# A change to a kernel

A Trainium2 kernel in Tile for eight cores. Each change is traced through the code before it is run; then its result is given, and at the end why.

## The reference

~~~python
import jax, jax.numpy as jnp
from jax import lax
import numpy as np
D_MODEL = 1024
BATCH = 1
SEQ = 1024
DEPTH = 1
DEC_BATCH = 1
DEC_SEQ = 512
PAST_LEN = 128
MIX_WIDTH = D_MODEL
HEAD_DIM = 64
D_FOURIER = MIX_WIDTH // 2
D_LRU = MIX_WIDTH - D_FOURIER
N_FOURIER_HEADS = D_FOURIER // HEAD_DIM
N_LRU_HEADS = D_LRU // HEAD_DIM
D_IN = D_FOURIER + 2 * D_LRU
CONV_WIDTH = 4
CONV_PAD_LEFT = 2
CONV_PAD_RIGHT = CONV_WIDTH - 1 - CONV_PAD_LEFT
LRU_C = 8.0
D_FF = 4 * D_MODEL
N_MOD = 6
EPS = 1e-6
kernel_name = "hybrid_fnet_rglru_adaln_encoder"
def rms_norm(x, g):
    xf = x.astype(jnp.float32)
    y = xf * lax.rsqrt(jnp.mean(xf * xf, axis=-1, keepdims=True) + EPS)
    return (y * g.astype(jnp.float32)).astype(x.dtype)
def fourier_mixer(u, w_f):
    b, s, _ = u.shape
    uh = u.reshape(b, s, N_FOURIER_HEADS, HEAD_DIM).astype(jnp.float32)
    f = jnp.fft.fft2(uh, axes=(1, 3), norm="ortho").real.astype(u.dtype)
    y = jnp.einsum("bshd,hde->bshe", f, w_f)
    return y.reshape(b, s, D_FOURIER)
def centred_depthwise_conv(u, w, bias):
    s = u.shape[1]
    up = jnp.pad(u, ((0, 0), (CONV_PAD_LEFT, CONV_PAD_RIGHT), (0, 0)))
    out = bias
    for k in range(CONV_WIDTH):
        out = out + up[:, k:k + s, :] * w[k]
    return out
def _lru_combine(e1, e2):
    a1, b1 = e1
    a2, b2 = e2
    return a1 * a2, a2 * b1 + b2
def rglru_direction(x, w_r, b_r, w_i, b_i, lam, reverse):
    b, s, _ = x.shape
    xh = x.reshape(b, s, N_LRU_HEADS, HEAD_DIM)
    r = jax.nn.sigmoid(jnp.einsum("bshd,hde->bshe", xh, w_r) + b_r).reshape(b, s, D_LRU)
    i = jax.nn.sigmoid(jnp.einsum("bshd,hde->bshe", xh, w_i) + b_i).reshape(b, s, D_LRU)
    log_a = -LRU_C * r * jax.nn.softplus(-lam)
    a = jnp.exp(log_a)
    mult = jnp.sqrt(jnp.maximum(-jnp.expm1(2.0 * log_a), 0.0))
    bx = mult * (i * x)
    _, h = lax.associative_scan(_lru_combine, (a, bx), axis=1, reverse=reverse)
    return h
def bidirectional_rglru(u, w_rg, b_rg, w_ig, b_ig, lam):
    uf = u.astype(jnp.float32)
    w_rg = w_rg.astype(jnp.float32); b_rg = b_rg.astype(jnp.float32)
    w_ig = w_ig.astype(jnp.float32); b_ig = b_ig.astype(jnp.float32)
    lam = lam.astype(jnp.float32)
    h_fwd = rglru_direction(uf, w_rg[0], b_rg[0], w_ig[0], b_ig[0], lam[0], reverse=False)
    h_bwd = rglru_direction(uf, w_rg[1], b_rg[1], w_ig[1], b_ig[1], lam[1], reverse=True)
    return (h_fwd + h_bwd).astype(u.dtype)
def encoder_layer(x, c, g_mix, g_mlp, w_mod, b_mod, w_in, w_fourier, conv_w, conv_b,
                  w_rgate, b_rgate, w_igate, b_igate, lru_lambda, w_out, w_ff1, w_ff2):
    mod = jax.nn.silu(c.astype(jnp.float32)) @ w_mod.astype(jnp.float32) + b_mod.astype(jnp.float32)
    mod = mod.astype(x.dtype)[:, None, :]
    shift1, scale1, gate1, shift2, scale2, gate2 = jnp.split(mod, N_MOD, axis=-1)
    h = rms_norm(x, g_mix) * (1.0 + scale1) + shift1
    z = h @ w_in
    u_f = z[..., :D_FOURIER]
    u_r = z[..., D_FOURIER:D_FOURIER + D_LRU]
    u_g = z[..., D_FOURIER + D_LRU:]
    y_f = fourier_mixer(u_f, w_fourier)
    u_c = centred_depthwise_conv(u_r, conv_w, conv_b)
    y_r = bidirectional_rglru(u_c, w_rgate, b_rgate, w_igate, b_igate, lru_lambda) * jax.nn.gelu(u_g)
    mix = jnp.concatenate([y_f, y_r], axis=-1) @ w_out
    x = x + gate1 * mix
    h = rms_norm(x, g_mlp) * (1.0 + scale2) + shift2
    ff = jnp.square(jax.nn.relu(h @ w_ff1)) @ w_ff2
    return x + gate2 * ff
def trunk(x, c, g_mix, g_mlp, w_mod, b_mod, w_in, w_fourier, conv_w, conv_b,
          w_rgate, b_rgate, w_igate, b_igate, lru_lambda, w_out, w_ff1, w_ff2, g_final):
    for l in range(DEPTH):
        x = encoder_layer(x, c, g_mix[l], g_mlp[l], w_mod[l], b_mod[l], w_in[l], w_fourier[l],
                          conv_w[l], conv_b[l], w_rgate[l], b_rgate[l], w_igate[l], b_igate[l],
                          lru_lambda[l], w_out[l], w_ff1[l], w_ff2[l])
    return rms_norm(x, g_final)
def setup_float32(seed: int = 0) -> dict:
    key = jax.random.key(0)
    ks = jax.random.split(key, 24)
    f32 = jnp.float32
    nrm = lambda k, shape, scale: (jax.random.normal(k, shape, f32) * scale).astype(f32)
    a0 = jax.random.uniform(ks[18], (DEPTH, 2, D_LRU), f32, 0.9, 0.999)
    return {
        "x_prompt": nrm(ks[0], (BATCH, SEQ, D_MODEL), 1.0),
        "x_sample": nrm(ks[1], (DEC_BATCH, DEC_SEQ, D_MODEL), 1.0),
        "c_prompt": nrm(ks[2], (BATCH, D_MODEL), 1.0),
        "c_sample": nrm(ks[3], (DEC_BATCH, D_MODEL), 1.0),
        "g_mix": 1.0 + nrm(ks[4], (DEPTH, D_MODEL), 0.02),
        "g_mlp": 1.0 + nrm(ks[5], (DEPTH, D_MODEL), 0.02),
        "w_mod": nrm(ks[6], (DEPTH, D_MODEL, N_MOD * D_MODEL), 0.5 * D_MODEL ** -0.5),
        "b_mod": nrm(ks[7], (DEPTH, N_MOD * D_MODEL), 0.02),
        "w_in": nrm(ks[8], (DEPTH, D_MODEL, D_IN), D_MODEL ** -0.5),
        "w_fourier": nrm(ks[9], (DEPTH, N_FOURIER_HEADS, HEAD_DIM, HEAD_DIM), HEAD_DIM ** -0.5),
        "conv_w": nrm(ks[10], (DEPTH, CONV_WIDTH, D_LRU), 0.5),
        "conv_b": nrm(ks[11], (DEPTH, D_LRU), 0.02),
        "w_rgate": nrm(ks[12], (DEPTH, 2, N_LRU_HEADS, HEAD_DIM, HEAD_DIM), HEAD_DIM ** -0.5),
        "b_rgate": nrm(ks[13], (DEPTH, 2, N_LRU_HEADS, HEAD_DIM), 0.02),
        "w_igate": nrm(ks[14], (DEPTH, 2, N_LRU_HEADS, HEAD_DIM, HEAD_DIM), HEAD_DIM ** -0.5),
        "b_igate": nrm(ks[15], (DEPTH, 2, N_LRU_HEADS, HEAD_DIM), 0.02),
        "lru_lambda": jnp.log(a0) - jnp.log1p(-a0),
        "w_out": nrm(ks[16], (DEPTH, MIX_WIDTH, D_MODEL), MIX_WIDTH ** -0.5),
        "w_ff1": nrm(ks[17], (DEPTH, D_MODEL, D_FF), D_MODEL ** -0.5),
        "w_ff2": nrm(ks[19], (DEPTH, D_FF, D_MODEL), D_FF ** -0.5),
        "g_final": 1.0 + nrm(ks[20], (D_MODEL,), 0.02),
    }
def reference_float32(x_prompt, x_sample, c_prompt, c_sample, g_mix, g_mlp, w_mod, b_mod, w_in,
              w_fourier, conv_w, conv_b, w_rgate, b_rgate, w_igate, b_igate, lru_lambda,
              w_out, w_ff1, w_ff2, g_final):
    y_prompt = trunk(x_prompt, c_prompt, g_mix, g_mlp, w_mod, b_mod, w_in, w_fourier, conv_w,
                     conv_b, w_rgate, b_rgate, w_igate, b_igate, lru_lambda, w_out, w_ff1,
                     w_ff2, g_final)
    y_sample = trunk(x_sample, c_sample, g_mix, g_mlp, w_mod, b_mod, w_in, w_fourier, conv_w,
                     conv_b, w_rgate, b_rgate, w_igate, b_igate, lru_lambda, w_out, w_ff1,
                     w_ff2, g_final)
    return (y_prompt, y_sample)
_drawn_inputs = setup_float32
def setup_float32(seed=0):
    import zlib
    import numpy as np
    out = dict(_drawn_inputs(seed))
    spreads = {}
    factors = {'g_mix': 8.0,
     'g_mlp': 18.057,
     'conv_b': 3.863,
     'b_rgate': 23.038,
     'b_igate': 8.0,
     'g_final': 8.049}
    for name, (base, spread) in spreads.items():
        noise = np.random.default_rng([zlib.crc32(name.encode()), seed]).standard_normal(out[name].shape)
        drawn = base * np.exp(spread * noise) if base else spread * noise
        out[name] = __import__('jax').numpy.asarray(drawn.astype(out[name].dtype))
    for name, factor in factors.items():
        out[name] = (out[name] * factor).astype(out[name].dtype)
    return out
def setup_inputs():
    return {k: jnp.asarray(v).astype(jnp.bfloat16) for k, v in setup_float32(0).items()}
def reference(**inputs):
    out = reference_float32(**{k: v.astype(jnp.float32) for k, v in inputs.items()})
    return jax.tree.map(lambda v: v.astype(jnp.bfloat16), out)
~~~

## The kernel

This version passes the check below. Parts that the changes do not touch are left out, as marked.

~~~python
import numpy as np
import ml_dtypes
import concourse.bass as bass
from concourse import mybir
from concourse.masks import make_identity
from concourse.libnrt import PhysicalAddress, get_dma_mask_from_physical, logical_to_physical_core_id
ACT = mybir.ActivationFunctionType
ALU = mybir.AluOpType
BF = mybir.dt.bfloat16
F32 = mybir.dt.float32
EPS = 1e-6
AXES = ("core_a", "core_b", "hbm")
GROUPS = [list(range(8))]
RSQ = ACT.Sqrt
RT2 = float(np.sqrt(2.0))
def input_shard_spec():
    return {
        "w_fourier": (None, AXES, None, None),
        "conv_w": (None, None, AXES),
        "conv_b": (None, AXES),
        "w_rgate": (None, None, AXES, None, None),
        "b_rgate": (None, None, AXES, None),
        "w_igate": (None, None, AXES, None, None),
        "b_igate": (None, None, AXES, None),
        "lru_lambda": (None, None, AXES),
    }
def _tables():
# ... lines 28 to 34 left out
    d = np.arange(64)
    a = 2 * np.pi * ((d[:, None] * d[None, :]) % 64) / 64
    c64 = np.concatenate([np.cos(a), np.cos(a), np.sin(a), np.sin(a)], axis=1) / 8
    b = ml_dtypes.bfloat16
    return c.astype(b), sn.astype(b), c64.astype(b), np.eye(128)[::-1].astype(b)
def kernel(tc, ins, outs):
    nc = tc.nc
    pid = nc.partition_id()
    pid_sp = nc.sync.partition_id()
    V, S, G, T, SY = nc.vector, nc.scalar, nc.gpsimd, nc.tensor, nc.sync
    np_c, np_s, np_c64, np_j = _tables()
    d_c = nc.inline_tensor(np_c, name="dft_c")
    d_s = nc.inline_tensor(np_s, name="dft_s")
    d_c64 = nc.inline_tensor(np_c64, name="dft_c64")
    d_j = nc.inline_tensor(np_j, name="antiid")
    def after(i, j, sync=True):
        cls = mybir.DependencyClass.Sync if sync else mybir.DependencyClass.NoSync
        tc.add_manual_dep(i.ins, j.ins.name, mybir.DependencyInfo(cls, mybir.DependencyReason.DATA), reason="order")
    from contextlib import ExitStack
    with ExitStack() as es:
        cst = es.enter_context(tc.tile_pool(name="cst", bufs=1))
        big = es.enter_context(tc.tile_pool(name="big", bufs=1))
        def at(name, shape, dt, kb):
            return big.tile(list(shape), dt, name=name, tag=name, offset=int(kb * 1024))
        def ct(name, shape, dt):
            return cst.tile(list(shape), dt, name=name)
        wk = es.enter_context(tc.tile_pool(name="wk", bufs=2))
        psp = es.enter_context(tc.tile_pool(name="psp", bufs=1, space=bass.MemoryType.PSUM))
# ... lines 63 to 78 stand in the diff
        for h in range(2):
# ... lines 80 to 91 stand in the diff
        jj_ = ct("jj", [128, 128], BF)
        wgd = ct("wgd", [128, 2, 64], BF)
        epsc = ct("epsc", [128, 1], F32)
        V.memset(epsc[:], EPS)
        warm = ct("warm", [128, 1], F32)
# ... lines 97 to 107 stand in the diff
        V.memset(wri[:], 0.0)
        GE = ct("GE", [128, 3, 128], BF)
        V.memset(GE[:], 0.0)
        U = [at("U0", [128, 1028], BF, 129), at("U1", [128, 516], BF, 131.0625)]
        for c in range(2):
            L = (1024, 512)[c]
            V.memset(U[c][:, 0:2], 0.0)
            V.memset(U[c][:, L + 1:L + 4], 0.0)
        yA = [at("yAP", [128, 8, 128], BF, 145), at("yAS", [128, 8, 64], BF, 144)]
        mall1 = at("mall1", [16, 256], F32, 190.5)
        mall2 = at("mall2", [16, 512], F32, 191.5)
        rall = ct("rall", [128, 8, 2], F32)
# ... lines 120 to 125 stand in the diff
        V.tensor_scalar(cs[:], cT[:], 0.5, None, op0=ALU.mult)
        sil = ct("sil", [128, 2, 8], BF)
        V.scalar_tensor_tensor(out=sil[:], in0=sc[:], scalar=1.0, in1=cs[:], op0=ALU.add, op1=ALU.mult)
        lab = ct("lab", [128, 4], F32)
# ... lines 130 to 155 stand in the diff
        inc_r = cc.remote_dma_broadcast_einops(rall[:], ssx[:], remote_sem=cc.sems[0], repeat="R p f -> S p R f")
        trig_r = cc.last_trigger
        cc.wait_inc(cc.sems[2], inc_m1, acquire=[mall1[:]])
        cc.wait_inc(cc.sems[0], inc_r, acquire=[rall[:]])
# ... lines 160 to 179 stand in the diff
        dft = [at("dftc", [128, 4, 513], BF, 113), at("dfts", [128, 4, 513], BF, 117.125)]
        for k in range(2):
            wload(dft[0][:, 2 * k:2 * k + 2].rearrange("p a b -> p (a b)"), d_c[:, k * 1026:(k + 1) * 1026])
            wload(dft[1][:, 2 * k:2 * k + 2].rearrange("p a b -> p (a b)"), d_s[:, k * 1026:(k + 1) * 1026])
        wmod2 = at("wmod2", [128, 8, 512], BF, 181.5)
        for h in range(4):
            wload(wmod2[:, 2 * h:2 * h + 2, :], wm[:, 2 * h:2 * h + 2, bass.ds(pid * 512 + 2048, 512)])
        wout = at("wout", [128, 8, 1024], BF, 64)
        for h in range(2):
# ... lines 189 to 209 stand in the diff
        modT1 = ct("modT1", [128, 16, 2], F32)
        V.tensor_copy(modT1[:].rearrange("p (r j) c -> p j r c", j=2), p_m[:, 0:32].rearrange("p (j r c) -> p j r c", j=2, c=2))
        A1 = ct("A1", [128, 8, 2], F32)
# ... lines 213 to 225 stand in the diff
        zt = at("zt", [128, 12, 192], BF, 121.25)
        fe = at("fe", [128, 4, 128], BF, 125.75)
        fo = at("fo", [128, 4, 64], BF, 126.75)
        ug = at("ug", [128, 1536], BF, 132.125)
        uc = at("uc", [128, 3, 512], BF, 135.125)
        hh = at("hh", [128, 3, 512], BF, 138.125)
        y = [at("yP", [128, 8, 128], BF, 141.125), at("yS", [128, 8, 64], BF, 189.5)]
        def z_pair(b):
            p = ps("z")
            for k in range(2):
                j = 2 * b + k
                c = j // 8
                for t in range(8):
                    lt = xP[:, j, t, :] if c == 0 else xS[:, j - 8, t, :]
                    T.matmul(p[:, k * 192:(k + 1) * 192], lhsT=lt, rhs=wsc[:, c, t, :], start=(t == 0), stop=(t == 7))
            for k in range(2):
                j = 2 * b + k
                r = rall[:, j, 0:1] if j < 8 else rsS[:, j - 8:j - 7]
                if k:
                    S.activation(zt[:, j, :], p[:, k * 192:(k + 1) * 192], ACT.Copy, scale=r)
                else:
                    V.tensor_scalar(zt[:, j, :], p[:, k * 192:(k + 1) * 192], r, None, op0=ALU.mult)
        tmpo = {2: (44, 46, 47, 49, 51, 53), 0: (80, 82, 83, 85, 87, 89), 1: (91, 93, 94, 96, 98, 100)}
        P = {}
        def ch_mm(q):
            c = q // 2
            p_u, p_g = ps("g"), ps("g")
            for k in range(4):
                j = 4 * q + k
                jr = (7 - j) if c == 0 else (19 - j)
                T.matmul(p_u[0:64, k * 128:(k + 1) * 128], lhsT=zt[:, j, 64:128], rhs=ident[:], start=True, stop=True)
                T.matmul(p_u[64:128, k * 128:(k + 1) * 128], lhsT=zt[:, jr, 64:128], rhs=jj_[:], start=True, stop=True)
            for k in range(4):
                j = 4 * q + k
                T.matmul(p_g[64:128, k * 128:(k + 1) * 128], lhsT=zt[:, j, 128:192], rhs=ident[:], start=True, stop=True)
            P["u", q], P["ug", q] = p_u, p_g
        def ch_u(q):
            c = q // 2
            o = 512 * (q % 2)
            p_u = P["u", q]
            S.activation(U[c][0:64, 2 + o:2 + o + 512], p_u[0:64, :], ACT.Identity, bias=bcol[0:64, c:c + 1])
            V.tensor_scalar(U[c][64:128, 1 + o:1 + o + 512], p_u[64:128, :], bcol[64:128, c:c + 1], None, op0=ALU.add)
        def ch_g(q):
            c = q // 2
            S.activation(ug[64:128, q * 512:(q + 1) * 512], P["ug", q][64:128, :], ACT.Identity, bias=bcol[64:128, 4 + c:5 + c])
            gt = at(f"gt{q}", [128, 512], F32, {2: 40, 0: 42, 1: 60}[q])[64:128]
            u = ug[64:128, q * 512:(q + 1) * 512]
            G.tensor_mul(gt, u, u)
            G.tensor_scalar(gt, gt, 0.044715, 1.0, op0=ALU.mult, op1=ALU.add)
            G.tensor_mul(gt, gt, u)
            P["g", q] = gt
        def conv(q):
            c = q // 2
            o = 512 * (q % 2)
            p_c = ps("g")
            for k in range(4):
                T.matmul(p_c[:], lhsT=dg[:, k, :], rhs=U[c][:, o + k:o + k + 512], start=(k == 0), stop=(k == 3))
            V.tensor_scalar(uc[:, q, :], p_c[:], svc[:, 4:5], None, op0=ALU.add)
        def gate_mm(q):
            for g in range(2):
# ... lines 286 to 293 stand in the diff
            a2 = at(f"a2{q}", [128, 512], F32, b[3])
            tl = at(f"tl{q}", [128, 512], F32, b[4])
            gx = at(f"gx{q}", [128, 512], F32, b[5])
# ... lines 297 to 310 stand in the diff
        def sqrt_(q):
            a2 = P[q][0]
            S.activation(a2[:], a2[:], ACT.Sqrt)
        def gelu_act(q):
            gt = P["g", q]
            S.activation(gt, gt, ACT.Tanh, scale=0.7978845608028654)
        def gelu_mul(q):
            u = ug[64:128, q * 512:(q + 1) * 512]
            V.scalar_tensor_tensor(out=u, in0=P["g", q], scalar=1.0, in1=u, op0=ALU.add, op1=ALU.mult)
        def lru_out(q):
            c = q // 2
            rq = (1, 0, 2)[q]
            p_h = ps("g")
            T.matmul(p_h[64:128, :], lhsT=identh[:, 0:64], rhs=hh[:, q, :], start=True, stop=False)
            T.matmul(p_h[64:128, :], lhsT=identh[:, 64:128], rhs=hh[:, rq, :][:, ::-1], start=False, stop=True)
            f = CN[c]
            ov = y[0][64:128, 4 * q:4 * q + 4, :] if c == 0 else y[1][64:128, :, :]
# ... lines 328 to 335 stand in the diff
        p_zb = ps("h")
        for t in range(8):
# ... lines 338 to 345 stand in the diff
        bcol = ct("bcol", [128, 6], F32)
        V.tensor_copy(bcol[:, 0:4], p_bc[:, 0:4])
# ... lines 348 to 395 stand in the diff
            for j in range(4):
# ... lines 397 to 414 stand in the diff
        T.matmul(p_gm[:, 128:192], lhsT=c64[:, 128:256], rhs=wf[:], start=True, stop=True)
        GO = ct("GO", [128, 2, 64], BF)
        for k, (o, sg) in enumerate(((0, 1.0), (128, -1.0), (128, 1.0))):
            V.tensor_scalar(GE[0:64, k, 0:64], p_gm[0:64, o:o + 64], sg, None, op0=ALU.mult)
            V.tensor_scalar(GE[64:128, k, 64:128], p_gm[64:128, o:o + 64], sg * RT2, None, op0=ALU.mult)
# ... lines 420 to 432 stand in the diff
        T.matmul(p_r[:, 0:256], lhsT=GE[:, 0, :], rhs=Eb[:, 1:257][:, ::-1], start=True, stop=False)
        T.matmul(p_r[:, 0:256], lhsT=GE[:, 2, :], rhs=Ob[:, 1:257][:, ::-1], start=False, stop=True)
        V.tensor_copy(y[1][0:64, 0:4, :], p_f[64:128, 0:256].rearrange("p (s f) -> p s f", f=64))
        V.tensor_copy(y[1][0:64, 4:8, :], p_r[64:128, 0:256].rearrange("p (s f) -> p s f", f=64))
        def a2a_send(c):
# ... lines 438 to 468 stand in the diff
            p = ps("h", (128, 8, n), BF)
            for t in range(8):
                T.transpose(p[:, t, :], xin[c][:, t * 128:(t + 1) * 128], ident[0:n, 0:n])
            S.activation(xo[:, :, CS[c]], p[:], ACT.Copy)
        w1 = []
        w1s = ins["w_ff1"][0].rearrange("(t p) n -> p t n", p=128)
        for q in range(16):
            w1.append(at(f"w1_{q}", [128, 8, 256], BF, 4 * q))
            for h in range(2):
                wload(w1[q][:, 4 * h:4 * h + 4], w1s[:, 4 * h:4 * h + 4, q * 256:(q + 1) * 256])
        p_g = ps("h", (128, 128), BF)
        T.transpose(p_g[:, 0:24], gsrc[:], ident[0:24, 0:24])
        V.tensor_copy(gall[:, 8:24], p_g[:, 8:24])
        modT2 = ct("modT2", [128, 32, 2], F32)
        A2 = ct("A2", [128, 8, 2], F32)
        def mod2_cols():
            p_m2 = ps("g")
            for j in range(4):
                T.transpose(p_m2[:, j * 16:(j + 1) * 16], mall2[:, j * 128:(j + 1) * 128], identf[:])
            V.tensor_copy(modT2[:].rearrange("p (r j) c -> p j r c", j=4), p_m2[:, 0:64].rearrange("p (j r c) -> p j r c", j=4, c=2))
            for c in range(2):
                V.scalar_tensor_tensor(out=A2[:, :, c], in0=modT2[:, 16:24, c], scalar=1.0, in1=gall[:, 8:16], op0=ALU.add, op1=ALU.mult)
        CO = [slice(64, 192), slice(0, 64)]
        x1 = at("x1", [128, 8, 192], F32, 150)
        ff = at("ff", [128, 32, 192], BF, 156)
        h2 = at("h2", [128, 8, 192], BF, 168)
        sq = at("sq", [128, 8, 192], BF, 171)
        xg = at("xg", [128, 8, 192], BF, 174)
        r2 = [ct("r2P", [128, 128], F32), ct("r2S", [128, 64], F32)]
        def mix_out(c, mid=None):
            n = CN[c]
            per = 4
            p_s = ps("h", (128, n))
            p_x = [ps("g", (128, per, n)) for _ in range(2)]
            for m in range(8):
                for r in range(8):
                    T.matmul(p_x[m // per][:, m % per, :], lhsT=wout[:, r, m * 128:(m + 1) * 128], rhs=yA[c][:, r, :], start=(r == 0), stop=(r == 7))
            if mid:
                mid()
            for b in range(2):
                ms = range(b * per, (b + 1) * per)
                for m in ms:
                    V.scalar_tensor_tensor(out=x1[:, m, CO[c]], in0=p_x[b][:, m % per, :], scalar=modT2[:, m, c:c + 1], in1=xo[:, m, CS[c]],
                                           op0=ALU.mult, op1=ALU.add)
                S.activation(sq[:, b * per:(b + 1) * per, CO[c]], x1[:, b * per:(b + 1) * per, CO[c]], ACT.Square)
            def rest():
                for m in range(8):
                    T.matmul(p_s[:], lhsT=onesm[:], rhs=sq[:, m, CO[c]], start=(m == 0), stop=(m == 7))
                S.activation(r2[c][:], p_s[:], RSQ, bias=epsc[:])
                V.reciprocal(r2[c][:], r2[c][:])
                for m in range(8):
                    t_ = wk.tile([128, n], F32, name="xr", tag=f"xr{c}")
                    V.scalar_tensor_tensor(out=t_[:], in0=x1[:, m, CO[c]], scalar=A2[:, m, c:c + 1], in1=r2[c][:], op0=ALU.mult, op1=ALU.mult)
                    S.activation(h2[:, m, CO[c]], t_[:], ACT.Identity, bias=modT2[:, 8 + m, c:c + 1])
            return rest
        def ff1(c, lo, hi):
            n = CN[c]
            per = 512 // n
            for b in range(lo, hi):
                p_f = ps("z", (128, per, n))
                for k in range(per):
                    f = b * per + k
                    for t in range(8):
                        T.matmul(p_f[:, k, :], lhsT=w1[f // 2][:, t, (f % 2) * 128:(f % 2) * 128 + 128], rhs=h2[:, t, CO[c]],
                                 start=(t == 0), stop=(t == 7))
                rl = wk.tile([128, per, n], BF, name="rl", tag="rl")
                S.activation(rl[:], p_f[:], ACT.Relu)
                V.tensor_mul(ff[:, b * per:(b + 1) * per, CO[c]], rl[:], rl[:])
        lru_out(0)
        lru_out(1)
# ... lines 539 to 547 left out
        w2s = ins["w_ff2"][0].rearrange("(f p) n -> p f n", p=128)
# ... lines 549 to 556 left out
        c2 = es.enter_context(tc.collective(replica_groups=GROUPS, shared_outs=[a[:] for a in ya], sems=2))
# ... lines 558 to 562 left out
        def ff2(g, q):
            n, lo = GN[g], GL[g]
            sl = slice(lo, lo + n)
            if q == 0:
                pq[g] = ps("z")
                po[g] = ps("h", (n, 1024), BF)
            for k in range(2):
                m = 2 * q + k
                p_x = ps("g", (128, n))
                for f in range(32):
                    T.matmul(p_x[:], lhsT=wf2[q][:, f, k * 128:(k + 1) * 128], rhs=ff[:, f, sl], start=(f == 0), stop=(f == 31))
                for h in range(n // 64):
                    c = 1 if g == 0 and h == 0 else 0
                    V.scalar_tensor_tensor(out=x1[:, m, lo + 64 * h:lo + 64 * h + 64], in0=p_x[:, 64 * h:64 * h + 64],
                                           scalar=modT2[:, 24 + m, c:c + 1], in1=x1[:, m, lo + 64 * h:lo + 64 * h + 64],
                                           op0=ALU.mult, op1=ALU.add)
                S.activation(sq[:, m, sl], x1[:, m, sl], ACT.Square)
                V.tensor_scalar(xg[:, m, sl], x1[:, m, sl], gall[:, 16 + m:17 + m], None, op0=ALU.mult)
                flush()
                def tail(m=m, g=g, sl=sl, n=n):
                    T.transpose(po[g][:, m * 128:(m + 1) * 128], xg[:, m, sl], ident[:])
                    T.matmul(pq[g][0:n, 0:1], lhsT=sq[:, m, sl], rhs=onesm[:, 0:1], start=(m == 0), stop=(m == 7))
                pend.append(tail)
        rf = ct("rf", [128, 2], F32)
        yo = [at("yo0", [128, 1024], BF, 177), at("yo1", [64, 1024], BF, 179)]
        def fin(g):
            flush()
            n = GN[g]
            S.activation(rf[0:n, g:g + 1], pq[g][0:n, 0:1], RSQ, bias=epsc[0:n, :])
            V.reciprocal(rf[0:n, g:g + 1], rf[0:n, g:g + 1])
            V.tensor_scalar(yo[g][:, 0:512], po[g][:, 0:512], rf[0:n, g:g + 1], None, op0=ALU.mult)
            S.activation(yo[g][:, 512:1024], po[g][:, 512:1024], ACT.Copy, scale=rf[0:n, g:g + 1])
        def send(g):
            for arm in tc.SwitchCoreId([mybir.EngineType.Pool], n=256):
                first = arm.logical - arm.logical % 8
                node = arm.node_id_4 & 1
                def hop(r):
                    src = logical_to_physical_core_id(first + r, node, trn_type="TRN2")
                    dst = logical_to_physical_core_id(first, node, trn_type="TRN2")
                    return src, dst, get_dma_mask_from_physical(src, dst)
                rank = arm.logical % 8
                src, dst, mask = hop(rank)
                assert src == arm.pa.phys and src // 8 == dst // 8
                pa = PhysicalAddress.from_phys(dst)
                c2.remote_dma_fused([bass.RemoteDMATransfer(
                    dma_engine_mask=mask, srcs=[yo[g][:]],
                    dsts=[bass.Dst(ya[g][:, rank, :], rid=pa.rid, pnc=pa.pnc, write_sem=c2.sems[g].sem)])])
                if rank == 0:
                    c2.wait_inc(c2.sems[g], sum(bin(hop(r)[2]).count("1") for r in range(8)), acquire=[ya[g][:]])
            op = outs[0][0].rearrange("(r h p) f -> h p r f", p=64, h=2)
            os_ = outs[1][0].rearrange("(r p) f -> p r f", p=64)
            for r in tc.Switch({mybir.EngineType.SP: pid_sp}, 8):
                if r == 0:
                    if g == 0:
                        SY.dma_start(out=os_, in_=ya[0][0:64])
                        SY.dma_start(out=op[0], in_=ya[0][64:128])
                    else:
                        SY.dma_start(out=op[1], in_=ya[1][:])
# ... lines 621 to 625 left out
~~~

## The check

Each version is built for the chip and then run in the instruction-level simulator with its race detector on. The run must end, and the outputs must be finite and agree with the reference within bounds. A version can fail by a data race, a semaphore race, a deadlock, NaN or inf, wrong values, a read of memory that it has not written, or a refusal by the build. The simulator fills memory that was never written with NaN and refuses most reads of bytes that still belong to an earlier tile. Tile gives a tile its slot at its first write; tiles of one tag take their slots in the order in which the code first writes them, while other ready work may be reordered; a deadlock over slots is found when the kernel is built. The race detector takes semaphore waits and drains, with what follows from them, as order. Queue order serves between TensorE's matmuls and transposes, except in the row-tile case below; on another engine it does not order a compute instruction's write after an earlier compute instruction's read, whatever the distance. It also counts as data races, when nothing orders them, two engines on one PSUM bank and 32-partition quadrant, reads included; two matmuls from different row tiles of one tiling mode into one bank and quadrant; and two Pool instructions in which different Q7 cores both read or both write the same 16 partitions, the cores being counted from each operand's start partition. A wait on an engine's compute instruction covers its earlier compute instructions. Most reads of SBUF or PSUM bytes last written under another tensor's name are refused, padding included.

## Change 1, to the kernel above

~~~diff
--- before.py
+++ after.py
@@ -63,16 +63,21 @@
         NB = {"z": 2, "g": 4, "h": 2}
         def ps(tag="g", shape=(128, 512), dt=F32):
             return psp.tile(list(shape), dt, name="ps_" + tag, tag=tag, bufs=NB[tag])
-        ms = es.enter_context(tc.manual_schedule(engines={mybir.EngineType.PE, mybir.EngineType.DVE, mybir.EngineType.Activation}))
+        ms = es.enter_context(tc.manual_schedule(engines={mybir.EngineType.PE, mybir.EngineType.DVE, mybir.EngineType.Activation,
+                                                  mybir.EngineType.Pool}))
         CN = [128, 64]
         CS = [slice(0, 128), slice(128, 192)]
         cT = ct("cT", [128, 2, 8], BF)
         S.dma_start(out=cT[:, 0, :], in_=ins["c_prompt"][0].rearrange("(p t) -> p t", t=8))
         S.dma_start(out=cT[:, 1, :], in_=ins["c_sample"][0].rearrange("(p t) -> p t", t=8))
+        gsrc = ct("gsrc", [24, 128], BF)
+        S.dma_start(out=gsrc[0:8, :], in_=ins["g_mix"][0].rearrange("(t p) -> t p", p=128))
         lam = ct("lam", [128, 1], BF)
         S.dma_start(out=lam[:], in_=ins["lru_lambda"].rearrange("o a d -> (o a d)"))
-        gsrc = ct("gsrc", [24, 128], BF)
-        S.dma_start(out=gsrc[0:8, :], in_=ins["g_mix"][0].rearrange("(t p) -> t p", p=128))
+        xr = [at("xrP", [128, 8, 1024], BF, 8), at("xrS", [128, 4, 1024], BF, 0)]
+        def xs_load(j):
+            return SY.dma_start(out=xr[1][:, j], in_=ins["x_sample"][0, 128 * j:128 * j + 128])
+        xs_load(0)
         bmod = ct("bmod", [1, 768], BF)
         wmod1 = at("wmod1", [128, 8, 256], BF, 32)
         wm = ins["w_mod"][0].rearrange("(p t) n -> p t n", t=8)
@@ -80,12 +85,12 @@
             SY.dma_start(out=wmod1[:, 4 * h:4 * h + 4], in_=wm[:, 4 * h:4 * h + 4, bass.ds(pid * 256, 256)])
         SY.dma_start(out=bmod[:, 0:256], in_=ins["b_mod"][:, bass.ds(pid * 256, 256)])
         xin = [at("xin0", [128, 1024], BF, 24), at("xin1", [64, 1024], BF, 26)]
+        win = at("win", [128, 8, 192], BF, 104)
+        for b in range(3):
+            SY.dma_start(out=win[:, :, b * 64:(b + 1) * 64],
+                         in_=ins["w_in"][0, :, bass.ds(pid * 64 + b * 512, 64)].rearrange("(t p) c -> p t c", p=128))
         SY.dma_start(out=xin[1][:], in_=ins["x_sample"][0, bass.ds(pid * 64, 64)])
         SY.dma_start(out=xin[0][:], in_=ins["x_prompt"][0, bass.ds(pid * 128, 128)])
-        xr = [at("xrP", [128, 8, 1024], BF, 8), at("xrS", [128, 4, 1024], BF, 0)]
-        for j in range(4):
-            SY.dma_start(out=xr[1][:, j], in_=ins["x_sample"][0, 128 * j:128 * j + 128])
-        win = at("win", [128, 8, 192], BF, 104)
         sv = ct("sv", [8, 128], BF)
         c64 = ct("c64", [64, 256], BF)
         wf = ct("wf", [64, 64], BF)
@@ -97,11 +102,14 @@
         S.activation(warm[:], epsc[:], ACT.Tanh)
         ident = ct("ident", [128, 128], BF)
         make_identity(nc, ident[:])
+        G.memset(sv[:], 0.0)
+        identh = ct("identh", [128, 128], BF)
         identf = ct("identf", [16, 16], F32)
         make_identity(nc, identf[:])
+        dummy = at("dummy", [128, 512], BF, 40)
+        V.memset(dummy[:], 0.0)
         oneb = ct("oneb", [1, 2], BF)
         V.memset(oneb[:], 1.0)
-        V.memset(sv[:], 0.0)
         onesm = ct("onesm", [128, 128], BF)
         V.memset(onesm[:], 1.0 / 1024)
         wri = ct("wri", [128, 2, 128], BF)
@@ -120,6 +128,13 @@
         cc_cm = tc.collective(replica_groups=GROUPS, sems=5,
                               shared_outs=[yA[0][:], yA[1][:], mall1[:], mall2[:], rall[:]])
         cc = cc_cm.__enter__()
+        G.dma_start(out=sv[0:4, 0:64], in_=ins["conv_w"][0])
+        G.dma_start(out=sv[4:5, 0:64], in_=ins["conv_b"][:, :])
+        G.dma_start(out=sv[5:6, :], in_=ins["b_rgate"][:, :, 0, :].rearrange("o a d -> o (a d)"))
+        G.dma_start(out=sv[6:7, :], in_=ins["b_igate"][:, :, 0, :].rearrange("o a d -> o (a d)"))
+        G.dma_start(out=wgd[:, 0, :], in_=ins["w_rgate"][0, :, 0].rearrange("a d e -> (a d) e"))
+        G.dma_start(out=wgd[:, 1, :], in_=ins["w_igate"][0, :, 0].rearrange("a d e -> (a d) e"))
+        G.tensor_scalar(identh[:], ident[:], 0.25, None, op0=ALU.mult)
         sc = ct("sc", [128, 2, 8], F32)
         S.activation(sc[:], cT[:], ACT.Tanh, scale=0.5)
         cs = ct("cs", [128, 2, 8], F32)
@@ -130,26 +145,38 @@
         S.activation(lab[:, 0:1], lam[:], ACT.Abs)
         S.activation(lab[:, 1:2], lab[:, 0:1], ACT.Exp, scale=-1.0)
         S.activation(lab[:, 2:3], lab[:, 1:2], ACT.Ln, bias=1.0)
+        S.activation(warm[:], lab[:, 2:3], RSQ)
         V.tensor_scalar(lab[:, 3:4], lam[:], -1.0, 0.0, op0=ALU.mult, op1=ALU.max)
         ssx = ct("ssx", [128, 2], F32)
         V.memset(ssx[:], 1.0)
         dump = [at("dump0", [128, 1024], BF, 48), at("dump1", [64, 1024], BF, 50)]
+        xP = at("xP", [128, 8, 8, 128], BF, 80)
+        xS = at("xS", [128, 4, 8, 128], BF, 96)
+        def tr(c, j):
+            p = ps("g", (128, 8, 128), BF)
+            for t in range(8):
+                T.transpose(p[:, t, :], xr[c][:, j, t * 128:(t + 1) * 128], ident[:])
+            dst = (xP, xS)[c]
+            V.tensor_copy(dst[:, j, 0:5], p[:, 0:5])
+            S.activation(dst[:, j, 5:8], p[:, 5:8], ACT.Copy)
+        for _ in range(4):
+            T.matmul(ps("h")[:], lhsT=ident[:], rhs=dummy[:], start=True, stop=True)
         pm = ps("z", (2, 512))
         for t in range(8):
             T.matmul(pm[:, 0:256], lhsT=sil[:, :, t], rhs=wmod1[:, t, :], start=(t == 0), stop=False)
         T.matmul(pm[:, 0:256], lhsT=oneb[:], rhs=bmod[:, 0:256], start=False, stop=True)
-        V.scalar_tensor_tensor(out=dump[1][:], in0=xin[1][:], scalar=1.0, in1=xin[1][:], op0=ALU.mult, op1=ALU.mult,
-                               accum_out=ssx[0:64, 1:2])
-        S.activation(dump[0][:], xin[0][:], ACT.Square, accum_out=ssx[:, 0:1])
         modrow1 = ct("modrow1", [2, 256], F32)
         V.tensor_copy(modrow1[:], pm[:, 0:256])
         inc_m1 = cc.remote_dma_broadcast_einops(mall1[:], modrow1[:], remote_sem=cc.sems[2], repeat="R c n -> S (R c) n")
         trig_m = cc.last_trigger
-        i = None
-        for b in range(3):
-            i = SY.dma_start(out=win[:, :, b * 64:(b + 1) * 64],
-                             in_=ins["w_in"][0, :, bass.ds(pid * 64 + b * 512, 64)].rearrange("(t p) c -> p t c", p=128))
-            after(i, trig_m)
+        tr(1, 0)
+        gall = ct("gall", [128, 24], F32)
+        p_g1 = ps("h", (128, 128), BF)
+        T.transpose(p_g1[:, 0:8], gsrc[0:8, :], ident[0:8, 0:8])
+        V.tensor_copy(gall[:, 0:8], p_g1[:, 0:8])
+        V.scalar_tensor_tensor(out=dump[1][:], in0=xin[1][:], scalar=1.0, in1=xin[1][:], op0=ALU.mult, op1=ALU.mult,
+                               accum_out=ssx[0:64, 1:2])
+        S.activation(dump[0][:], xin[0][:], ACT.Square, accum_out=ssx[:, 0:1])
         S.activation(ssx[:], ssx[:], RSQ, scale=1.0 / 1024, bias=epsc[:])
         V.reciprocal(ssx[:], ssx[:])
         V.tensor_copy(ssx[64:128, 1:2], ssx[0:64, 1:2])
@@ -160,20 +187,20 @@
         loads = []
         def wload(out, in_):
             i = SY.dma_start(out=out, in_=in_)
-            after(i, trig_r if len(loads) < 4 else loads[-4])
+            if len(loads) < 6:
+                after(i, trig_m)
+            elif len(loads) < 9:
+                after(i, trig_r)
+            else:
+                after(i, loads[-4])
             loads.append(i)
+        for j in range(1, 4):
+            loads.append(xs_load(j))
+        SY.dma_start(out=jj_[:], in_=d_j[:, :])
         for j in range(8):
             wload(xr[0][:, j], ins["x_prompt"][0, 128 * j:128 * j + 128])
-            if j == 3:
-                SY.dma_start(out=jj_[:], in_=d_j[:, :])
-                SY.dma_start(out=sv[0:4, 0:64], in_=ins["conv_w"][0])
-                SY.dma_start(out=sv[4:5, 0:64], in_=ins["conv_b"][:, :])
-                SY.dma_start(out=sv[5:6, :], in_=ins["b_rgate"][:, :, 0, :].rearrange("o a d -> o (a d)"))
-                SY.dma_start(out=sv[6:7, :], in_=ins["b_igate"][:, :, 0, :].rearrange("o a d -> o (a d)"))
-                SY.dma_start(out=wgd[:, 0, :], in_=ins["w_rgate"][0, :, 0].rearrange("a d e -> (a d) e"))
-                SY.dma_start(out=wgd[:, 1, :], in_=ins["w_igate"][0, :, 0].rearrange("a d e -> (a d) e"))
-                SY.dma_start(out=c64[:], in_=d_c64[:, :])
-                SY.dma_start(out=wf[:], in_=ins["w_fourier"][0, 0])
+        SY.dma_start(out=c64[:], in_=d_c64[:, :])
+        SY.dma_start(out=wf[:], in_=ins["w_fourier"][0, 0])
         SY.dma_start(out=gsrc[8:16, :], in_=ins["g_mlp"][0].rearrange("(t p) -> t p", p=128))
         SY.dma_start(out=gsrc[16:24, :], in_=ins["g_final"].rearrange("(t p) -> t p", p=128))
         SY.dma_start(out=bmod[:, 256:768], in_=ins["b_mod"][:, bass.ds(pid * 512 + 2048, 512)])
@@ -189,21 +216,13 @@
             for r in range(4):
                 wload(wout[64 * h:64 * h + 64, 2 * r:2 * r + 2],
                       ins["w_out"][0, 512 * h + 128 * r:512 * h + 128 * r + 128, :].rearrange("(r p) n -> p r n", p=64))
-        xP = at("xP", [128, 8, 8, 128], BF, 80)
-        xS = at("xS", [128, 4, 8, 128], BF, 96)
-        def tr(c, j):
-            p = ps("g", (128, 8, 128), BF)
-            for t in range(8):
-                T.transpose(p[:, t, :], xr[c][:, j, t * 128:(t + 1) * 128], ident[:])
-            dst = (xP, xS)[c]
-            V.tensor_copy(dst[:, j, 0:4], p[:, 0:4])
-            S.activation(dst[:, j, 4:8], p[:, 4:8], ACT.Copy)
-        for j in range(4):
+        for j in range(1, 4):
             tr(1, j)
-        gall = ct("gall", [128, 24], F32)
-        p_g1 = ps("h", (128, 128), BF)
-        T.transpose(p_g1[:, 0:8], gsrc[0:8, :], ident[0:8, 0:8])
-        V.tensor_copy(gall[:, 0:8], p_g1[:, 0:8])
+        V.tensor_copy(sv[0:5, 64:128], sv[0:5, 0:64])
+        p_sv = ps("h", (128, 128), BF)
+        T.transpose(p_sv[:, 0:8], sv[:], ident[0:8, 0:8])
+        svc = ct("svc", [128, 8], F32)
+        V.tensor_copy(svc[:], p_sv[:, 0:8])
         p_m = ps("h")
         for j in range(2):
             T.transpose(p_m[:, j * 16:(j + 1) * 16], mall1[:, j * 128:(j + 1) * 128], identf[:])
@@ -213,13 +232,27 @@
         for c in (1, 0):
             V.scalar_tensor_tensor(out=A1[:, :, c], in0=modT1[:, 8:16, c], scalar=1.0, in1=gall[:, 0:8], op0=ALU.add, op1=ALU.mult)
         wsc = at("wsc", [128, 2, 8, 192], BF, 107)
-        def scale_win(c):
-            for t in range(8):
-                if t % 2:
-                    S.activation(wsc[:, c, t, :], win[:, t, :], ACT.Copy, scale=A1[:, t, c:c + 1])
-                else:
-                    V.tensor_scalar(wsc[:, c, t, :], win[:, t, :], A1[:, t, c:c + 1], None, op0=ALU.mult)
-        scale_win(1)
+        for t in range(8):
+            if t in (2, 5, 7):
+                S.activation(wsc[:, 1, t, :], win[:, t, :], ACT.Copy, scale=A1[:, t, 1:2])
+            else:
+                V.tensor_scalar(wsc[:, 1, t, :], win[:, t, :], A1[:, t, 1:2], None, op0=ALU.mult)
+        for t in range(8):
+            G.tensor_scalar(wsc[:, 0, t, :], win[:, t, :], A1[:, t, 0:1], None, op0=ALU.mult)
+        dk = ct("dk", [128, 4], F32)
+        G.tensor_copy(dk[0:64, :], svc[0:64, 0:4])
+        G.tensor_copy(dk[64:128, :], svc[64:128, 0:4][:, ::-1])
+        dg = ct("dg", [128, 4, 128], BF)
+        for k in range(4):
+            G.tensor_scalar(dg[:, k, :], ident[:], dk[:, k:k + 1], None, op0=ALU.mult)
+        G.tensor_copy(wri[0:64, :, 0:64], wgd[0:64])
+        G.tensor_copy(wri[64:128, :, 64:128], wgd[64:128])
+        hb = ct("hb", [128, 2], F32)
+        V.tensor_scalar(hb[:], svc[:, 5:7], 0.5, None, op0=ALU.mult)
+        hs = ct("hs", [128, 3], F32)
+        V.tensor_add(lab[:, 3:4], lab[:, 3:4], lab[:, 2:3])
+        for k, f in enumerate((-4.0, 4.0)):
+            V.tensor_scalar(hs[:, k:k + 1], lab[:, 3:4], f, None, op0=ALU.mult)
         rsS = ct("rsS", [128, 4], F32)
         V.tensor_copy(rsS[0:64, :], rall[0:64, 0:8:2, 1])
         V.tensor_copy(rsS[64:128, :], rall[64:128, 1:8:2, 1])
@@ -286,8 +319,15 @@
                 p_t = ps("g")
                 T.matmul(p_t[:], lhsT=wri[:, g, :], rhs=uc[:, q, :], start=True, stop=True)
                 P["t", q, g] = p_t
-        def gate_act(q):
+        def gate_act(q, part=None):
             b = tmpo[q]
+            if part is None or part == 0:
+                gate_act1(q, b)
+            if part is None or part == 1:
+                gate_act2(q)
+            if part is None or part == 2:
+                gate_act3(q)
+        def gate_act1(q, b):
             thr = at(f"thr{q}", [128, 512], F32, b[0])
             thi = at(f"thi{q}", [128, 512], BF, b[1])
             aa = at(f"aa{q}", [128, 512], F32, b[2])
@@ -297,14 +337,18 @@
             for g, th in enumerate((thr, thi)):
                 S.activation(th[:], P["t", q, g][:], ACT.Tanh, scale=0.5, bias=hb[:, g:g + 1])
             S.activation(aa[:], thr[:], ACT.Exp, scale=hs[:, 0:1], bias=hs[:, 0:1])
+            P[q] = (a2, gx, aa, tl, thr, thi)
+        def gate_act2(q):
+            a2, gx, aa, tl, thr, thi = P[q]
             S.activation(tl[:], thr[:], ACT.Tanh, scale=hs[:, 1:2], bias=hs[:, 1:2])
             V.scalar_tensor_tensor(out=gx[:], in0=thi[:], scalar=1.0, in1=uc[:, q, :], op0=ALU.add, op1=ALU.mult)
             V.tensor_mul(a2[:], aa[:], aa[:])
+        def gate_act3(q):
+            a2, gx, aa, tl, thr, thi = P[q]
             V.scalar_tensor_tensor(out=a2[:], in0=a2[:], scalar=1.0, in1=tl[:], op0=ALU.add, op1=ALU.mult)
             V.tensor_scalar(a2[:], a2[:], 0.0, None, op0=ALU.max)
-            P[q] = (a2, gx, aa)
         def lru_scan(q):
-            a2, gx, aa = P[q]
+            a2, gx, aa = P[q][:3]
             V.tensor_mul(gx[:], gx[:], a2[:])
             init = hh[:, 0, 511:512] if q == 1 else 0.0
             V.tensor_tensor_scan(hh[:, q, :], aa[:], gx[:], init, op0=ALU.mult, op1=ALU.add)
@@ -328,8 +372,6 @@
             V.tensor_mul(ov, p_h[64:128, :].rearrange("p (s f) -> p s f", f=f),
                          ug[64:128, q * 512:(q + 1) * 512].rearrange("p (s f) -> p s f", f=f))
         z_pair(4)
-        tr(0, 0)
-        tr(0, 1)
         z_pair(5)
         sh1 = ct("sh1", [128, 8, 2], BF)
         V.tensor_copy(sh1[:], modT1[:, 0:8, :])
@@ -338,8 +380,7 @@
             T.matmul(p_zb[0:2, 0:192], lhsT=sh1[:, t, :], rhs=win[:, t, :], start=(t == 0), stop=(t == 7))
         zb = ct("zb", [2, 192], F32)
         V.tensor_copy(zb[:], p_zb[0:2, 0:192])
-        scale_win(0)
-        tr(0, 2)
+        tr(0, 0)
         p_bc = ps("h")
         for k, (o, lo) in enumerate(((64, 0), (64, 64), (0, 0), (0, 64), (128, 64))):
             T.matmul(p_bc[lo:lo + 64, 2 * (k // 2):2 * (k // 2) + 2], lhsT=zb[:, o:o + 64], rhs=identf[0:2, 0:2], start=True, stop=True)
@@ -348,48 +389,36 @@
         V.tensor_copy(bcol[64:128, 4:6], p_bc[64:128, 4:6])
         ch_mm(2)
         ch_u(2)
-        tr(0, 3)
+        tr(0, 1)
         ch_g(2)
         z_pair(0)
-        V.tensor_copy(sv[0:5, 64:128], sv[0:5, 0:64])
-        p_sv = ps("h", (128, 128), BF)
-        T.transpose(p_sv[:, 0:8], sv[:], ident[0:8, 0:8])
-        svc = ct("svc", [128, 8], F32)
-        V.tensor_copy(svc[:], p_sv[:, 0:8])
-        dk = ct("dk", [128, 4], F32)
-        V.tensor_copy(dk[0:64, :], svc[0:64, 0:4])
-        V.tensor_copy(dk[64:128, :], svc[64:128, 0:4][:, ::-1])
-        dg = ct("dg", [128, 4, 128], BF)
-        for k in range(4):
-            V.tensor_scalar(dg[:, k, :], ident[:], dk[:, k:k + 1], None, op0=ALU.mult)
-        hb = ct("hb", [128, 2], F32)
-        V.tensor_scalar(hb[:], svc[:, 5:7], 0.5, None, op0=ALU.mult)
-        hs = ct("hs", [128, 3], F32)
-        V.tensor_add(lab[:, 3:4], lab[:, 3:4], lab[:, 2:3])
-        for k, f in enumerate((-4.0, 4.0)):
-            V.tensor_scalar(hs[:, k:k + 1], lab[:, 3:4], f, None, op0=ALU.mult)
-        V.tensor_copy(wri[0:64, :, 0:64], wgd[0:64])
-        V.tensor_copy(wri[64:128, :, 64:128], wgd[64:128])
-        identh = ct("identh", [128, 128], BF)
-        V.tensor_scalar(identh[:], ident[:], 0.25, None, op0=ALU.mult)
+        tr(0, 2)
+        conv(2)
+        tr(0, 3)
         tr(0, 4)
-        conv(2)
+        gate_mm(2)
+        z_pair(1)
+        gate_act(2, 0)
         tr(0, 5)
-        z_pair(1)
-        gate_mm(2)
+        gate_act(2, 1)
+        z_pair(2)
         tr(0, 6)
-        gate_act(2)
         tr(0, 7)
-        z_pair(2)
+        gate_act(2, 2)
+        z_pair(3)
+        G.tensor_copy(fe[:, :, 64:128], zt[:, 8:12, 0:64])
         gelu_act(2)
-        gelu_mul(2)
-        z_pair(3)
+        sqrt_(2)
         uf = zt[:, :, 0:64]
-        G.tensor_copy(fe[:, :, 64:128], uf[:, 8:12])
-        sqrt_(2)
         V.tensor_add(fe[:, :, 0:64], uf[:, 0:4], uf[:, 4:8])
         V.tensor_sub(fo[:], uf[:, 0:4], uf[:, 4:8])
+        pm2 = ps("z", (2, 512))
+        for t in range(8):
+            T.matmul(pm2[:], lhsT=sil[:, :, t], rhs=wmod2[:, t, :], start=(t == 0), stop=False)
+        T.matmul(pm2[:], lhsT=oneb[:], rhs=bmod[:, 256:768], start=False, stop=True)
         ch_mm(0)
+        gelu_mul(2)
+        lru_scan(2)
         ch_u(0)
         p_e, p_d = ps("h"), ps("h")
         for k, p in enumerate((p_e, p_d)):
@@ -397,18 +426,20 @@
                 T.matmul(p[:, 0:257], lhsT=fe[:, j, :], rhs=dft[k][:, j, 0:257], start=(j == 0), stop=(j == 3))
         ch_mm(1)
         ch_u(1)
-        lru_scan(2)
-        ch_g(0)
-        ch_g(1)
         Eb = at("Eb", [128, 257], BF, 127.25)
         Ob = at("Ob", [128, 257], BF, 127.8125)
         EOb = at("EOb", [128, 256], BF, 128.375)
         S.activation(Eb[:], p_e[:, 0:257], ACT.Copy)
         S.activation(Ob[:], p_d[:, 0:257], ACT.Copy)
-        conv(0)
-        conv(1)
         V.scalar_tensor_tensor(out=Eb[0:64, 0:1], in0=bcol[0:64, 2:3], scalar=32.0, in1=p_e[0:64, 0:1], op0=ALU.mult, op1=ALU.add)
         V.scalar_tensor_tensor(out=Eb[64:128, 0:1], in0=bcol[64:128, 3:4], scalar=16.0, in1=p_e[64:128, 0:1], op0=ALU.mult, op1=ALU.add)
+        modrow2 = at("modrow2", [2, 512], F32, 57)
+        S.activation(modrow2[:], pm2[:], ACT.Copy)
+        inc_m2 = cc.remote_dma_broadcast_einops(mall2[:], modrow2[:], remote_sem=cc.sems[3], repeat="R c n -> S (R c) n")
+        cc.wait_inc(cc.sems[3], inc_m2, acquire=[mall2[:]])
+        ch_g(0)
+        ch_g(1)
+        conv(0)
         p_gm = ps("z")
         T.matmul(p_gm[:, 0:64], lhsT=c64[:, 0:128], rhs=wf[:], start=True, stop=True)
         T.matmul(p_gm[:, 64:128], lhsT=c64[:, 64:192], rhs=wf[:], start=True, stop=True)
@@ -420,13 +451,9 @@
         for k, sg in enumerate((-1.0, 1.0)):
             V.tensor_copy(GO[0:64, k, :], p_gm[0:64, 64:128])
             V.tensor_scalar(GO[64:128, k, :], p_gm[64:128, 64:128], sg, None, op0=ALU.mult)
+        lru_out(2)
+        conv(1)
         gate_mm(0)
-        gate_act(0)
-        p_o = ps("h")
-        for k in range(2):
-            for j in range(4):
-                T.matmul(p_o[64 * k:64 * k + 64, 0:256], lhsT=fo[:, j, :], rhs=dft[k][:, j, 257:513], start=(j == 0), stop=(j == 3))
-        lru_out(2)
         p_f, p_r = ps("z"), ps("h")
         T.matmul(p_f[:, 0:256], lhsT=GE[:, 0, :], rhs=Eb[:, 0:256], start=True, stop=False)
         T.matmul(p_f[:, 0:256], lhsT=GE[:, 1, :], rhs=Ob[:, 0:256], start=False, stop=True)
@@ -438,31 +465,28 @@
             inc = cc.remote_dma_broadcast_einops(yA[c][:], y[c][:], remote_sem=cc.sems[(1, 4)[c]], rearrange="R p S f -> S p R f")
             cc.wait_inc(cc.sems[(1, 4)[c]], inc, acquire=[yA[c][:]])
         a2a_send(1)
-        S.activation(EOb[:], p_o[:, 0:256], ACT.Copy)
+        gate_act(0)
+        p_o = ps("h")
+        for k in range(2):
+            for j in range(4):
+                T.matmul(p_o[64 * k:64 * k + 64, 0:256], lhsT=fo[:, j, :], rhs=dft[k][:, j, 257:513], start=(j == 0), stop=(j == 3))
         gate_mm(1)
         gate_act(1)
         gelu_act(0)
         gelu_act(1)
+        S.activation(EOb[:], p_o[:, 0:256], ACT.Copy)
+        S.activation(y[0][0:64, 0:4, 0:128:2], p_f[0:64, 0:256].rearrange("p (s f) -> p s f", f=64), ACT.Copy)
+        S.activation(y[0][0:64, 4:8, 0:128:2], p_r[0:64, 0:256].rearrange("p (s f) -> p s f", f=64), ACT.Copy)
         gelu_mul(0)
         gelu_mul(1)
-        S.activation(y[0][0:64, 0:4, 0:128:2], p_f[0:64, 0:256].rearrange("p (s f) -> p s f", f=64), ACT.Copy)
-        S.activation(y[0][0:64, 4:8, 0:128:2], p_r[0:64, 0:256].rearrange("p (s f) -> p s f", f=64), ACT.Copy)
         p_n = ps("h")
         T.matmul(p_n[0:64, 0:256], lhsT=GO[:, 0, :], rhs=EOb[:], start=True, stop=True)
         T.matmul(p_n[0:64, 256:512], lhsT=GO[:, 1, :], rhs=EOb[:, ::-1], start=True, stop=True)
         sqrt_(0)
         sqrt_(1)
+        S.activation(y[0][0:64, :, 1:128:2], p_n[0:64, :].rearrange("p (s f) -> p s f", f=64), ACT.Copy)
         lru_scan(0)
         lru_scan(1)
-        pm2 = ps("z", (2, 512))
-        for t in range(8):
-            T.matmul(pm2[:], lhsT=sil[:, :, t], rhs=wmod2[:, t, :], start=(t == 0), stop=False)
-        T.matmul(pm2[:], lhsT=oneb[:], rhs=bmod[:, 256:768], start=False, stop=True)
-        modrow2 = at("modrow2", [2, 512], F32, 48)
-        S.activation(modrow2[:], pm2[:], ACT.Copy)
-        inc_m2 = cc.remote_dma_broadcast_einops(mall2[:], modrow2[:], remote_sem=cc.sems[3], repeat="R c n -> S (R c) n")
-        cc.wait_inc(cc.sems[3], inc_m2, acquire=[mall2[:]])
-        S.activation(y[0][0:64, :, 1:128:2], p_n[0:64, :].rearrange("p (s f) -> p s f", f=64), ACT.Copy)
         xo = at("xo", [128, 8, 192], BF, 147)
         for c in (1, 0):
             n = CN[c]
~~~

### Trace

1. The hunks, in order.
- Pool joins `tc.manual_schedule`. The `gsrc` load moves up; `xr` is created earlier with `xs_load(0)`.
- `win` (104 KB) is loaded at the start instead of after `trig_m`.
- `sv` is zeroed by Pool. `identh` becomes a Pool product. `dummy` (40 KB, 1 KB long) is new.
- The `sv` and `wgd` loads go to the Pool queue.
- `warm` gets a second write. `xP`/`xS`/`tr` move up with a 5/3 split; four `ps("h")` matmuls read `dummy`; `tr(1, 0)` and `p_g1` move up.
- `wload` waits change: `trig_m`, `trig_r`, then `loads[-4]`.
- `p_sv`, `svc`, `hb`, `hs` move up. `wsc[:, 0]`, `dk`, `dg` and the `wri` copies go to Pool.
- `gate_act` splits in three; `P[q]` holds six entries.
- `tr`, `conv`, `gate`, `z_pair`, `pm2`, `p_o`, `lru_out(2)` are reordered; `modrow2` moves from 48 KB to 57 KB; the `mall2` exchange is earlier.

2. Space at fixed offsets. `dummy` covers 40 to 41; `gt2` covers 40 to 42 and is first written in `ch_g(2)`, long after the four matmuls. `modrow2` is 2 KB, 57 to 59: `gx2` ends at 55, `gt1` starts at 60, `dump1` ends at 52. The later `w1_14` (56 to 60) takes its bytes through an ordinary release. `xP` 80 to 96, `xS` 96 to 104, `win` 104 to 107 and `wsc` 107 to 113 do not touch. No overlap is left.

3. `sv`. `G.memset(sv[:], 0.0)` writes all 8 rows before the DMAs fill rows 0 to 6, and `V.tensor_copy(sv[0:5, 64:128], sv[0:5, 0:64])` follows them. Row 7 is transposed as zeros. These are tracked accesses to one tile, so the Pool DMA waits for the memset and VectorE for the DMAs. `svc` exists before `hb`, `dk` and `conv(2)`.

4. First reads of other moved names. `p_g1` reads `gsrc[0:8]`, loaded above. `A1` reads `gall[:, 0:8]`, now copied earlier. `lab[:, 3:4]` gets its max before `V.tensor_add(lab[:, 3:4], ...)`. `warm` takes the root of a logarithm above 1, hence finite. `fe[:, :, 64:128]` reads `zt[:, 8:12, 0:64]`, written by `z_pair(4)` and `z_pair(5)`. `identh` is written before `lru_out(2)`. Nothing is read before its writer.

5. z inputs. `z_pair(0)` needs `xP` tiles 0 and 1: `tr(0, 0)`, `tr(0, 1)` precede it. `z_pair(1)` needs 2 and 3, `z_pair(2)` 4 and 5, `z_pair(3)` 6 and 7; each `tr` stands above its pair. `ch_mm(0)` reads `jr` = 7 to 4, after `z_pair(3)`.

6. `tr` split. `p[:, 0:5]` and `p[:, 5:8]` cover 8 blocks of one 2 KiB bank. VectorE and ScalarE read one bank, a collision if simultaneous by the Trainium skill's PSUM page. The tile is a single tensor, and Tile serialises two engines within a tensor's bank.

7. Tag "z", two slots. The order is `pm`, pairs 4, 5, 0, 1, 2, 3, then `pm2`, `p_gm`, `p_f`. `pm2` takes pair 2's slot, freed by its two `zt` copies. `p_gm` takes pair 3's. `p_f` takes `pm2`'s, freed by `S.activation(modrow2[:], pm2[:], ACT.Copy)`, which ScalarE issues before anything that needs `p_f`. No cycle.

8. Tag "h", two slots. Four dummies without readers, `p_g1`, `p_sv`, `p_m`, `p_zb`, `p_bc`, `p_e`, `p_d`, `p_r`, `p_o`, `p_n`. `p_r` replaces `p_e` after the `Eb` reads; `p_o` replaces `p_d` after `Ob`. `p_n` needs `p_o` or `p_r` free: the readers of `p_r` are the VectorE `y[1]` copy and one ScalarE `y[0]` copy, both above `p_n`. ScalarE's preceding `EOb` needs only `p_o`. It drains.

9. Tag "g", four slots. At the tightest point `ch_mm(0)` and `ch_mm(1)` hold four. Their `p_u` slots go with `ch_u(0)` and `ch_u(1)`; `p_ug` waits for `ch_g`, which sits behind `Eb`, `Ob` and `modrow2`. Those need `p_e`, `p_d`, `pm2`, all earlier on TensorE or between the `ch_mm` calls. `conv(0)` takes a freed `p_u`. It also closes.

10. Could Pool's fixed order hang on a wait? Each send precedes its wait on every core: `trig_m`, `trig_r`, then waits on `sems[2]` and `sems[0]`; later the `mall2` send and wait on `sems[3]`, then `ch_g(0)`, `ch_g(1)`, then `a2a_send(1)`. `modrow2` needs `sil`, `wmod2` and `bmod`, whose loads need only earlier loads and triggers. No producer of `modrow2` sits behind the wait. Counts and semaphores are unaltered.

11. `wload`. Three `xs_load` entries are in `loads`, so prompt loads 0 to 2 follow `trig_m`, 3 to 5 follow `trig_r`, and load 6 follows `loads[-4]`, entry 5. Every index exists.

12. Gate split. Part 0 stores `P[q] = (a2, gx, aa, tl, thr, thi)`; parts 1 and 2 unpack that order; `lru_scan` takes `[:3]` and `sqrt_` takes `[0]`. For q = 2 parts 0, 1, 2 come before `sqrt_(2)`, and `lru_scan(2)` comes later. Arithmetic is the same.

13. Pool operands: all SBUF, with fp32 pointer scalars; `svc` and `A1` are SBUF copies of PSUM. The reversed `svc[64:128, 0:4][:, ::-1]` is an element step within a partition; the Trainium skill does not say that Pool refuses it.

14. Q7 cores. `G.tensor_copy(dk[64:128, :], ...)` starts at partition 64, so core 0 serves 64 to 79, while core 4 served them in the last `wsc[:, 0, 7]`. The same holds for `dg` followed by `wri[64:128]`. Does a wait stand between? `dg` reads `dk`, a tracked dependency, and Tile must sync there. Between `wsc` and `dk` no data is shared, and no printed wait is seen; `svc` was ready before `A1`. The kernel before the change had a similar pair, `ch_g(2)` on 64:128 and the full `fe` copy, with no printed wait either; that is only a hint that Tile adds the order. The question stays open.

15. Weighing. Slots, space, first reads, semaphores and values close on printed lines. The riskiest new access is the half-partition Pool copy of `dk` beside the full-width `wsc` scaling. It would be a data race if Tile puts no wait there. The line `G.tensor_scalar(dg[:, k, :], ident[:], dk[:, k:k + 1], ...)`, whose dependency forces a wait on the `dk` copies, orders `dg` after them and closes no part of it. The forecast leans to a pass, with a data race as the main alternative.

Verdict before the run: it passes the check (chance of passing: 62 in 100).

### Result

The version passed the check.

## Why change 1 passed

A near version gave wrong values:

~~~text
AssertionError: relative error 7.796360e-01 > 2e-2
assert 0.7796359746467536 < 0.02
~~~

From that version to this one:

~~~diff
--- before.py
+++ after.py
@@ -219,4 +219,5 @@
         for j in range(1, 4):
             tr(1, j)
+        V.tensor_copy(sv[0:5, 64:128], sv[0:5, 0:64])
         p_sv = ps("h", (128, 128), BF)
         T.transpose(p_sv[:, 0:8], sv[:], ident[0:8, 0:8])
~~~

The near version broke at `sv`. The moved loads fill only columns 0 to 63 of rows 0 to 4: `G.dma_start(out=sv[0:4, 0:64], ...)` and `G.dma_start(out=sv[4:5, 0:64], ...)`. Columns 64 to 127 keep the zeros of `G.memset(sv[:], 0.0)` until `V.tensor_copy(sv[0:5, 64:128], sv[0:5, 0:64])` copies columns 0 to 63 of rows 0 to 4 over them, and that line now stands two lines above `T.transpose(p_sv[:, 0:8], sv[:], ident[0:8, 0:8])`.

The transpose turns those columns into partitions 64 to 127 of `svc`. They feed `G.tensor_copy(dk[64:128, :], svc[64:128, 0:4][:, ::-1])`, hence the taps in `dg` for the reversed direction, and the bias `svc[:, 4:5]` in `conv`.

The near version differs by that one line. Without it the reversed half has zero taps and zero bias, so its `uc` is zero, as is its `hh`, whose scans start from 0.0 or, for q = 1, from the zero at `hh[:, 0, 511:512]`. `lru_out` then adds nothing from that direction. Because of the memset the values are finite, which fits the message: a relative error of 0.78, no NaN and no refused read. The rule comes from the code: transposed columns become partitions, so both halves of `sv` must be filled first.

The trace in hindsight. The forecast was right. Step 3 decided it: it quotes the copy that the near version lacks, puts it after the DMAs, and has `svc` before `conv(2)`. It does not say that columns 64 to 127 would otherwise stay zero.

Step 14 is right that no printed wait orders `wsc` before `dk`: the `dk` copies read `svc`, which VectorE writes before `A1`, so the wait of `wsc` on `A1` already covers it. The wait that it names, of `dg` on `dk`, does not stand between `dg` and `wri[64:128]`, and that pair it leaves unanswered. It leaves the doubt over Q7 cores open; the pass settles it for the checker only, not the chip. Step 13's doubt about the reversed Pool operand is settled for the build and simulator.

Three steps are false in part, without effect on the forecast. Step 10 treats `cc.wait_inc` as a wait in Pool's order; here it only announces the count, itself holds no engine, and makes later accesses of the buffers in `acquire=`, such as `mall2`, wait, so `ch_g(0)` is not held by it. Step 4 speaks of a logarithm above 1; the argument of `ACT.Ln` is above 1, and the logarithm lies between 0 and 0.7, which still has a finite root. Step 13 calls `A1` a copy of PSUM; it is a VectorE product of the SBUF tiles `modT1` and `gall`.

To carry over. When a staging tile that is zeroed and then half-filled by DMA is moved together with its transpose, check that the copy filling the other half still stands between the loads and the transpose; the memset turns an omission into finite wrong values.
